# A change to a kernel

A Trainium2 kernel in raw Bass. Each change is traced through the code before it is run; then its result is given, and at the end why.

## The inputs

From the reference program:

~~~python
D_MODEL = 1024
BATCH = 1
SEQ = 256
DEPTH = 2
N_MIXERS = 2
ROPE_THETA = 500000.0
ROT_DIM = 16
Q_BLOCK = 128
NORM_EPS = 1e-6
NEG_INF = -1e30
DA_HEAD_DIM = 64
DA_V_DIM = 2 * DA_HEAD_DIM
DA_HEADS = D_MODEL // DA_V_DIM
NSA_HEAD_DIM = 64
NSA_HEADS = D_MODEL // NSA_HEAD_DIM
NSA_KV_GROUPS = 2
NSA_HEADS_PER_GROUP = NSA_HEADS // NSA_KV_GROUPS
NSA_CMP_BLOCK = 32
NSA_CMP_STRIDE = 16
NSA_CMP_HIDDEN = 4 * NSA_HEAD_DIM
NSA_SEL_BLOCK = 64
NSA_TOP_N = 16
NSA_WINDOW = 512
NSA_FORCE = 1e4
NSA_IN_DIM = NSA_HEADS * NSA_HEAD_DIM + 6 * NSA_KV_GROUPS * NSA_HEAD_DIM + 3 * NSA_HEADS
MOE_GROUPS = 4
MOE_EXPERTS_PER_GROUP = 8
MOE_EXPERTS = MOE_GROUPS * MOE_EXPERTS_PER_GROUP
MOE_TOP_K = 2
MOE_HIDDEN = D_MODEL // 4
N_MEM = 256
MLSTM_HEADS = 4
MLSTM_HEAD_DIM = D_MODEL // 16
MLSTM_WIDTH = MLSTM_HEADS * MLSTM_HEAD_DIM
MLSTM_CHUNK = 64
MLSTM_CONV = 4
CONF_CHANNELS = D_MODEL // 4
CONF_KERNEL = 31
FOX_HEADS = 8
FOX_HEAD_DIM = D_MODEL // 16
FOX_BLOCK = 128
def setup_inputs(seed=0):
    out = dict(first_inputs(seed))
    for name, value in second_inputs(seed + 1).items():
        if name != "x":
            out[name + "_2"] = value
    return out
def setup_inputs(seed=0):
    import zlib
    import numpy as np
    out = dict(_drawn_inputs(seed))
    spreads = {}
    factors = {'nsa_cmp_pos': 4.171,
     'nsa_cmp_b1': 8.0,
     'moe_b_group': 4.867,
     'moe_b_expert': 2.715,
     'mlstm_conv_b_2': 3.1,
     'mlstm_b_i_2': 64.0,
     'conf_ln_w_2': 3.873,
     'conf_ln_b_2': 2.941,
     'norm_xattn_w_2': 4.175,
     'norm_mem_w_2': 3.564,
     'norm_final_w_2': 8.416,
     'norm_ffn_w_2': 3.726}
    for name, (base, spread) in spreads.items():
        noise = np.random.default_rng([zlib.crc32(name.encode()), seed]).standard_normal(out[name].shape)
        drawn = base * np.exp(spread * noise) if base else spread * noise
        out[name] = __import__('jax').numpy.asarray(drawn.astype(out[name].dtype))
    for name, factor in factors.items():
        out[name] = (out[name] * factor).astype(out[name].dtype)
    return out
~~~

## The kernel

This version passes the check below. Parts that the changes do not touch are left out, as marked.

~~~python
import math
from contextlib import ExitStack
import numpy as np
import concourse.bass as bass
from concourse import mybir
P = 128
D = 1024
T = 256
KC = D // P
NTILE = 256
HID = 256
NEG = -1e30
# ... lines 13 to 24 left out
TAIL = 6
W2 = 17
FEW = 64
# ... lines 28 to 36 stand in the diff
ACT = mybir.ActivationFunctionType
AX = mybir.AxisListType
ROW_TILES = [
# ... lines 40 to 47 left out
for _t, _rows in enumerate(ROW_TILES):
    _at = 0
# ... lines 50 to 58 stand in the diff
    CAT[_name] = _at
    _at += _n
NCONST = _at
# ... lines 62 to 74 left out
TILE0, LIN0, OWNER = {}, {}, []
# ... lines 76 to 78 left out
    LIN0[_name] = len(OWNER)
# ... lines 80 to 102 left out
    return chunk_order(n).index((c, 1)) + 1
# ... lines 104 to 118 stand in the diff
UNITS = {"m0": 12, "m1": 12, "m2": 3 * M2}
# ... lines 120 to 140 left out
def emptied(who, lin):
    return sum(1 for w in OWNER[:lin + 1] if w == who)
def build(nc, t):
    ctx = ExitStack()
    with ctx:
# ... lines 146 to 148 left out
        def S(name):
            if name not in sems:
                sems[name] = ctx.enter_context(nc.semaphore(name))
            return sems[name]
        CON = sb("CON", [P, NCONST])
# ... lines 154 to 156 left out
        X = sb("X", [P, KC, T])
        H = sb("H", [P, KC, T])
        MEM = sb("MEM", [P, KC, T])
        BIG = sb("BIG", [P, 4 * KC, T])
        Q = BIG[:, 0:KC, :]
        K = BIG[:, KC:2 * KC, :]
        V = BIG[:, 2 * KC:3 * KC, :].rearrange("p (s c) t -> p s (c t)", s=2)
        O = BIG[:, 3 * KC:4 * KC, :]
        OTOK = O.rearrange("p (s c) t -> p s (c t)", s=2)
        YTOK = Q.rearrange("p (s c) t -> p s (c t)", s=2)
# ... lines 167 to 185 left out
        SQ = sb("SQ", [P, KC, T])
        ATT = sb("ATT", [P, 3, 2, 2, T])
        SM, PR, PN = (ATT[:, i] for i in range(3))
        PT = sb("PT", [P, 2, 2, T])
# ... lines 190 to 195 left out
        RS = sb("RS", [P, 2, T])
# ... lines 197 to 199 left out
        LAM = sb("LAM", [P, 16])
        LAMR = PN[:, 0, 0, :]
# ... lines 202 to 214 left out
        FIRST = sb("FIRST", [P, 4 * QMAX], I32)
        ITEMS = sb("ITEMS", [P, 2], I32)
# ... lines 217 to 228 left out
        PSB = [ctx.enter_context(nc.psum_tensor(f"B{i}", [P, 512], F32)) for i in range(8)]
# ... lines 230 to 236 stand in the diff
            a = CAT[name]
            return CON[0:rows, a:a + (n or dict(CONSTS)[name])]
        def col(name, i=0):
            return COLS[:, COL[name] + i:COL[name] + i + 1]
        ident = con("ident")
        def two(ap):
            return ap.rearrange("p (s t) -> p s t", s=2)
        def over2(ap):
            return ap.unsqueeze(1).to_broadcast([P, 2, T])
        causal = [con("causal")[:, 0:P], con("causal")[:, P:3 * P]]
# ... lines 247 to 292 left out
        ATTENDED = dict(STAGES)
        BEFORE, so_far = {}, (0, 0)
        for name, pairs in STAGES:
            BEFORE[name] = so_far
            so_far = (so_far[0] + len(pairs), so_far[1] + n_closed(pairs, len(pairs)))
        def outputs_of(tag, n):
            return BEFORE[tag][1] + n
# ... lines 300 to 312 left out
        NORMS = {"n0": (X, H, AG[:, 0, :], mods(0, 0)), "m0": (X, H, AG[:, 1, :], mods(0, 3)),
# ... lines 314 to 322 left out
        def nth(tag):
            return ORDER.index(tag) + 1
# ... lines 325 to 335 stand in the diff
            return (SLOT0[tag] + u) % RING
# ... lines 337 to 340 left out
            return S(f"f_in_{tag}{slot_of(tag, u)}"), (w * uses + (u // RING + 1)) * 16
# ... lines 342 to 355 stand in the diff
                kind, n = holder
                if kind == "static":
                    sp.wait_ge(S("a_used"), n + 1)
            def load_unit(name, i, src):
# ... lines 360 to 363 left out
                sp.dma_start(W[:, slot, 0:width], src).then_inc(S(f"a_in{slot}"), 16)
# ... lines 365 to 378 left out
            def load_quads(tag, src):
# ... lines 380 to 389 left out
                sp.wait_ge(S(f"f_used_{tag}"), quads * 12)
            def load_wide(tag, src):
# ... lines 392 to 394 left out
                sp.wait_ge(S("plan"), NTH[tag] + 1)
                final = sp.value_load(ITEMS[0:1, 1:2], min_val=1 + TAIL, max_val=W2 - 1)
                with sp.Fori(0, final) as before:
                    first = sp.value_load(FIRST[0:1, bass.ds(before + 1, 1)], min_val=0, max_val=3 * M2 * (E2 - 1))
# ... lines 399 to 404 stand in the diff
                sp.dma_start(RB[:, :, :].rearrange("p a b -> p (a b)"),
                             t["route_b"].to_broadcast([P, 108])).then_inc(S("rest_in"), 16)
                sp.dma_start(PB[:, :], t["pre_b"]).then_inc(S("rest_in"), 16)
                sp.dma_start(W2D[:, :, :, :].rearrange("p a b c -> p (a b c)"), t["cmp_w2"]).then_inc(S("rest_in"), 16)
            for run in RUNS:
# ... lines 410 to 413 left out
                else:
                    for name in run:
# ... lines 416 to 418 left out
                        elif name.startswith("ada"):
                            for k in range(KC):
                                load_unit(name, k, t["ada"][KC * int(name[3:]) + k])
                            if name == "ada0":
# ... lines 423 to 432 stand in the diff
                return nc.tensor.matmul(out, lhsT, rhs, start=start, stop=stop, **kw)
            pe.wait_ge(S("con_in"), 16)
            pe.wait_ge(S("rows_in"), 64)
# ... lines 436 to 449 left out
            def ada_unit(i, k):
                slot, use = USE[AT[f"ada{i}", k]]
                pe.wait_ge(S(f"a_in{slot}"), 16 * use)
                if k == 0 and i >= 1:
                    pe.wait_ge(S("ada_copied"), i)
                for j in range(4):
                    last = mm(PSB[1][BLK * j:BLK * j + BLK, :], CACT[:, k, :], W[:, slot, 512 * j:512 * j + 512],
                              k == 0, k == KC - 1)
                last.then_inc(S("a_used"), 1)
            def ada_turn(i):
                pe.wait_ge(S("ada_copied"), i + 1)
                if i >= 1:
                    pe.wait_ge(S("mods"), i)
                for b in range(4):
                    last = nc.tensor.transpose(PSB[0][:, P * b:P * b + P], ADA_ROWS[i][:, P * b:P * b + P], ident)
                last.then_inc(S("ada_cols"), 1)
            def tile(name, i, src, tokens=False, nk=KC, fresh=None, halfway=None):
                (slot, use), q = USE[AT[name, i]], LIN0[name] + i
                pe.wait_ge(S(f"a_in{slot}"), 16 * use)
                if q >= 2:
                    pe.wait_ge(S(f"lin_{OWNER[q - 2]}"), emptied(OWNER[q - 2], q - 2))
# ... lines 471 to 479 stand in the diff
                            last = mm(o, src[:, k, s * P:s * P + P], w[:, k, :], k == 0, k == nk - 1)
# ... lines 481 to 485 left out
            def linear(name, src, tokens=False, nk=KC, fresh=None):
# ... lines 487 to 496 stand in the diff
                    last = mm(PSB[3][:, 0:T], con("mean_d"), SQ[:, k, :], k == 0, k == KC - 1)
                if i == 3:
                    last.then_inc(S("mean_sq"), 1)
            def norm(tag):
                for i in range(4):
                    mean_of(tag, i)
            def rope(tag, pairs, some):
                for r in some:
                    x, ready = pairs[r]
                    pe.wait_ge(S("lin_act"), ready)
                    if r >= 2:
                        pe.wait_ge(S(f"rope_use_{tag}"), r - 1)
                    mm(PSB[4 + r % 2][:, :], con("rope"), x.rearrange("p c t -> p (c t)"), True, True).then_inc(
                        S(f"rope_mm_{tag}"), 1)
            def steps(tag):
                pairs = ATTENDED[tag]
# ... lines 513 to 533 left out
                def turn(p):
# ... lines 535 to 538 left out
                    for u in x["turns"]:
                        bank = [PSB[6], PSB[2]][u]
                        for kt, kr in enumerate(x["rows"]):
                            for qt in range(2):
                                if full(x, kt, qt):
                                    last = nc.tensor.transpose(bank[0:kr, kt * T + qt * P:kt * T + qt * P + P],
                                                               a[:, u, qt, kt * P:kt * P + kr], ident)
                    last.then_inc(S("turned"), 1)
# ... lines 547 to 554 stand in the diff
                    for kt, kr in enumerate(x["rows"]):
# ... lines 556 to 562 left out
            def attend(tag):
# ... lines 564 to 571 stand in the diff
                        scores(p + 2)
                    for i, k in ada_units(tag, p):
# ... lines 574 to 592 stand in the diff
                    if r >= 1:
                        pe.wait_ge(S("group_rms"), 2 * (GROUPED[tag] + r) - 1)
                    mm(PSB[3][:, :], con(matrix), SQ[:, 2 * r:2 * r + 2, :].rearrange("p c t -> p (c t)"),
                       True, True).then_inc(S("group_mean"), 1)
            def route(tag, small):
                pe.wait_ge(S("rest_in"), 64)
                a, w = SAT[small]
                for k in range(KC):
                    pe.wait_ge(S("normed"), filled(tag) - KC + k + 1)
                    for s in range(2):
# ... lines 603 to 612 stand in the diff
                    for s in range(2):
                        for c in range(2):
# ... lines 615 to 621 stand in the diff
                mm(PSB[3][:, sets:2 * sets], con("ones"), m0, True, False)
# ... lines 623 to 629 stand in the diff
                def gather(w):
# ... lines 631 to 638 left out
                def quad(w):
# ... lines 640 to 672 left out
                    for r in range(4):
                        if r % 2 == 0:
                            pe.wait_ge(S(f"ytk_{tag}"), w * 2 + (r // 2 + 1))
                        if r >= 2:
                            pe.wait_ge(S(f"added_{tag}"), w * 4 + (r - 1))
                        for c in range(2):
                            k = 2 * r + c
# ... lines 680 to 686 stand in the diff
                with pe.Fori(1, quads) as w:
                    quad(w)
            def moe_wide(tag):
# ... lines 690 to 799 left out
                final = many + TAIL
# ... lines 801 to 803 left out
            def ffn(tag, n):
                base = AT[tag, (0, 0)]
                def gate_up(c):
# ... lines 807 to 810 left out
                        pe.wait_ge(S(f"up_{tag}"), c - 1)
# ... lines 812 to 817 stand in the diff
                    last.then_inc(S("a_used"), 2)
                def down(c):
# ... lines 820 to 822 left out
                    for k in range(KC):
                        for s in range(2):
                            a = 1024 * s + P * k
                            last = mm(PSB[4 + k // 2][:, (k % 2) * T:(k % 2) * T + T], W[:, slot, a:a + P],
# ... lines 827 to 833 stand in the diff
                        gate_up(c + 1)
# ... lines 835 to 864 left out
            for k in range(KC):
                ada_unit(0, k)
            ada_turn(0)
# ... lines 868 to 889 stand in the diff
                tile("nsa_q", i, H)
# ... lines 891 to 901 left out
            for b in range(2):
                for kt in range(2):
# ... lines 904 to 912 stand in the diff
            pe.wait_ge(S("outputs"), outputs_of("a1", 8))
            linear("nsa_o", O)
# ... lines 915 to 917 left out
            for l in range(2):
# ... lines 919 to 921 left out
                for k in range(KC):
                    pe.wait_ge(S("normed"), filled(f"x{l}") - KC + k + 1)
# ... lines 924 to 988 left out
                def scores_of_the_first():
                    pe.wait_ge(S("lin_act"), emptied("act", LIN0[f"x_q{l}"]))
# ... lines 991 to 993 left out
                pe.wait_ge(S("lin_act"), emptied("act", LIN0[f"x_q{l}"] + 1))
# ... lines 995 to 999 left out
                pe.wait_ge(S("outputs"), outputs_of(f"xt{l}", 4))
# ... lines 1001 to 1004 left out
# ... lines 1005 to 1013 stand in the diff
                                                   H[:, 2 * r + c, s * P:s * P + P], ident)
                last.then_inc(S("y_tr"), 1)
        @block.scalar
        def _(act):
            fn = nc.scalar.activation
            def lin(name, i, out, func=ACT.Copy):
                act.wait_ge(S("a_used"), AT[name, i] + 1)
                fn(out, two(PSB[(LIN0[name] + i) % 2][:, :]), func).then_inc(S("lin_act"), 1)
            def inverse_root(out, mean, name, count):
                fn(out, mean, ACT.Ln, bias=con("eps")).then_inc(S(name), 1)
                act.wait_ge(S(name), 2 * count - 1)
                fn(out, out, ACT.Exp, scale=-0.5).then_inc(S(name), 1)
            def norm_root(tag):
                act.wait_ge(S("mean_sq"), nth(tag))
# ... lines 1028 to 1031 left out
            def norm_shift(tag):
                _, dst, _, shift = NORMS[tag]
# ... lines 1034 to 1038 left out
            def norm(tag):
                norm_root(tag)
                norm_shift(tag)
# ... lines 1042 to 1046 left out
            def ada_copy(i):
                act.wait_ge(S("a_used"), AT[f"ada{i}", KC - 1] + 1)
                if i >= 1:
                    act.wait_ge(S("ada_cols"), i)
                fn(ADA_ROWS[i], PSB[1][:, :], ACT.Copy).then_inc(S("ada_copied"), 1)
            def steps(tag):
                pairs = ATTENDED[tag]
# ... lines 1054 to 1078 left out
                def outputs(p):
                    x = pairs[p]
                    if x["outs"]:
                        act.wait_ge(S("mixed"), p0 + p + 1)
                    for u, out in enumerate(x["outs"]):
                        fn(O[:, out, :], out_bank(pairs, p, u)[:, 0:T], ACT.Copy).then_inc(S("outputs"), 1)
                return exps, transposed, outputs
# ... lines 1086 to 1113 stand in the diff
                    if r >= 1:
                        act.wait_ge(S("group_done"), GROUPED[tag] + r)
                    inverse_root(RS[:, :, :], two(PSB[3][:, :]), "group_rms", GROUPED[tag] + r + 1)
# ... lines 1117 to 1122 left out
            def tokens(tag):
                for r in range(4):
                    act.wait_ge(S("htok_mm"), 4 * NTH[tag] + r + 1)
                    fn(HTOK[:, :, r * T:(r + 1) * T], two(PSB[4 + r][:, :]), ACT.Copy).then_inc(
                        S("htok"), 1)
            def moe_quads(tag):
                tokens(tag)
                def gathered(w):
# ... lines 1131 to 1134 left out
                def quad(w):
# ... lines 1136 to 1145 left out
                    for half in range(2):
# ... lines 1147 to 1154 stand in the diff
                with act.Fori(1, quads) as w:
                    quad(w)
            def moe_wide(tag):
# ... lines 1158 to 1160 left out
                def gathered(w):
# ... lines 1162 to 1205 left out
                final = many + TAIL
                put(final)
            def ffn(tag, n):
                base = AT[tag, (0, 0)]
                for c in range(n):
                    act.wait_ge(S("a_used"), base + after_up(n, c))
# ... lines 1212 to 1217 stand in the diff
                n = sum(k for _, k in ROW_TILES[i])
# ... lines 1219 to 1221 left out
            fn(CACT[:, :, :], cols8("c").unsqueeze(2).to_broadcast([P, KC, BLK]), ACT.Silu).then_inc(S("cact"), 1)
# ... lines 1223 to 1227 left out
            fn(SIN[:, :], SM[:, 1, 0, :], ACT.Sin).then_inc(S("tables"), 1)
            fn(COS[:, :], SM[:, 0, 0, :], ACT.Sin, scale=-1.0, bias=con("halfpi")).then_inc(S("tables"), 1)
            root_tables()
            act.wait_ge(S("lam_dot"), 1)
            fn(LAM[:, 2:4], LAM[:, 0:2], ACT.Exp).then_inc(S("lam_exp"), 1)
            ada_copy(0)
# ... lines 1234 to 1239 stand in the diff
            for i in range(4):
                lin("diff_k", i, K[:, 2 * i:2 * i + 2, :])
# ... lines 1242 to 1247 stand in the diff
            root_tables()
            norm("n1")
# ... lines 1250 to 1272 left out
            for l in range(2):
# ... lines 1274 to 1300 left out
                exps, transposed, outputs = steps(f"ml{l}")
# ... lines 1302 to 1365 left out
            def link(ins):
                pool_n[0] += 1
                ins.then_inc(S("pool_done"), 1)
                pool.wait_ge(S("pool_done"), pool_n[0])
# ... lines 1370 to 1392 left out
        def _(dve):
            done = [0]
            v = nc.vector
            def link(ins):
                done[0] += 1
                ins.then_inc(S("dve_done"), 1)
                dve.wait_ge(S("dve_done"), done[0])
            def squares_of(tag, i):
                src, c = NORMS[tag][0], 2 * i
                v.tensor_tensor(SQ[:, c:c + 2, :], src[:, c:c + 2, :], src[:, c:c + 2, :],
                                ALU.mult).then_inc(S("squares"), 1)
            def norm_squares(tag):
                for i in range(4):
                    if tag in ("n0", "mem"):
                        dve.wait_ge(S("x_cp"), i + 1 if tag == "n0" else i + 5)
                    squares_of(tag, i)
            def norm_apply(tag):
                src, dst, gain, shift = NORMS[tag]
                dve.wait_ge(S("rms"), 2 * nth(tag))
                for c in range(KC):
                    ins = v.scalar_tensor_tensor(out=(dst if shift is None else SQ)[:, c, :], in0=src[:, c, :],
                                                 scalar=gain[:, c:c + 1], in1=RS[:, 0, :],
                                                 op0=ALU.mult, op1=ALU.mult)
                    ins.then_inc(S("normed" if shift is None else "scaled"), 1)
                if shift is None:
                    dve.wait_ge(S("normed"), filled(tag))
            def norm(tag):
                norm_squares(tag)
                norm_apply(tag)
            def ada_take(i):
                dve.wait_ge(S("ada_cols"), i + 1)
                by_tile = lambda ap: ap.rearrange("p (j b) -> p j b", j=4)
                at = COL["ada_b"] + 16 * i
                ins = v.tensor_tensor(by_tile(MODS[:, 16 * i:16 * i + 16]),
                                      PSB[0][:, :].rearrange("p (b j r) -> p j b r", b=4, j=4)[:, :, :, 0],
                                      by_tile(COLS[:, at:at + 16]), ALU.add)
                ins.then_inc(S("mods"), 1)
                dve.wait_ge(S("mods"), i + 1)
                for part, gain in ((1, 0), (4, 1), (7, 2), (10, 3)):
                    if part // 2 == i:
                        link(v.scalar_tensor_tensor(out=AG[:, gain, :], in0=MODS[:, part * KC:part * KC + KC], scalar=1.0,
                                                    in1=cols8("norm_g", gain), op0=ALU.add, op1=ALU.mult))
# ... lines 1435 to 1440 left out
            def steps(tag):
                pairs = ATTENDED[tag]
# ... lines 1443 to 1485 left out
                            link(v.tensor_tensor(f, f, con("cmp_valid").unsqueeze(1).to_broadcast([P, 2, 2]), ALU.mult))
# ... lines 1487 to 1498 left out
            def attend(tag):
                pairs = ATTENDED[tag]
                front, back = steps(tag)
                def fronts(p):
                    for q in range(len(pairs)):
                        held = q - 1 if q and pairs[q - 1]["kind"] == "ml" else q - 2
                        if max(held, -1) == p:
# ... lines 1506 to 1528 stand in the diff
                if gate is None:
                    ins = v.tensor_tensor(X[:, 2 * i:2 * i + 2, :], two(bank[:, :]), X[:, 2 * i:2 * i + 2, :],
                                          ALU.add)
                else:
                    for s in range(2):
                        c = 2 * i + s
                        ins = v.scalar_tensor_tensor(out=X[:, c, :], in0=bank[:, s * T:s * T + T],
                                                     scalar=gate[:, c:c + 1], in1=X[:, c, :],
# ... lines 1537 to 1543 stand in the diff
                                    O[:, 2 * r:2 * r + 2, :], ALU.mult).then_inc(S("group_sq"), 1)
            def first_max(x, mx, n, hot, tmp, low):
# ... lines 1546 to 1551 left out
                link(v.tensor_tensor(hot[:, :, 0:n], tmp[:, :, 0:n],
                                     low.unsqueeze(2).to_broadcast([P, 2, n]), ALU.is_equal))
            def route(tag, k, w):
                v.memset(IPOS[:, :, :], -1.0)
                v.memset(IWT[:, :, :], 0.0)
                dve.wait_ge(S("rl"), NTH[tag] + 1)
                dve.wait_ge(S("rest_in"), 64)
                for s in range(2):
                    ins = v.tensor_tensor(LG[:, s, 0:w], LOGITS[s][:, 0:w], RB[:, k, 0:w], ALU.add)
                link(ins)
                ne = E2 if tag == "m2" else E1
# ... lines 1563 to 1615 left out
            def moe_quads(tag, gate):
                cnt, own, upto, before, left = (WRK4[:, 32 * i:32 * i + 32] for i in range(5))
# ... lines 1618 to 1640 left out
                    link(v.tensor_scalar(steps, con("iota")[:, 0:7], float(BLK), float(BLK), ALU.mult, ALU.add))
# ... lines 1642 to 1644 left out
                    link(v.tensor_tensor_scan(upto, own, con("zero")[:, 0:E1], 0.0, ALU.add, ALU.add))
                    link(v.tensor_tensor(before, upto, own, ALU.subtract))
                    link(v.tensor_tensor(sq[0], con("iota")[:, 0:XTRA].unsqueeze(2).to_broadcast([P, XTRA, E1]),
                                         by_item(before), ALU.subtract))
# ... lines 1649 to 1660 left out
                    link(v.tensor_tensor(sq[2], sq[1], by_item(con("iota")[:, 0:E1]), ALU.mult))
                    link(v.tensor_reduce(left[:, 0:XTRA], sq[2], AX.X, ALU.add))
                    v.tensor_scalar(FIRST[:, 0:E1], con("iota")[:, 0:E1], 3.0, None, ALU.mult)
                    v.tensor_scalar(FIRST[:, E1:E1 + XTRA], left[:, 0:XTRA], 3.0, None, ALU.mult)
                    link(v.tensor_scalar(steps[:, 0:4], con("iota")[:, 0:4], 4.0, None, ALU.mult))
# ... lines 1666 to 1693 left out
            def moe_wide(tag):
# ... lines 1695 to 1700 left out
                        ins = v.tensor_scalar(PICK[:, s, :], con("iota"), IPOS[:, s, at], None, ALU.is_equal)
# ... lines 1702 to 1732 left out
                        v.tensor_scalar(by_block(full), con("iota")[:, 0:3].unsqueeze(2).to_broadcast([P, 3, sets]),
                                        float(CAP), None, ALU.mult)
# ... lines 1735 to 1742 left out
                        link(v.tensor_tensor_scan(upto, big, con("zero")[:, 0:CANDS], 0.0, ALU.add, ALU.add))
                        link(v.tensor_tensor_scan(rest, small, con("zero")[:, 0:CANDS], 0.0, ALU.add, ALU.add))
# ... lines 1745 to 1773 left out
                        link(v.tensor_tensor(hot, con("iota")[:, 0:wmax].unsqueeze(2).to_broadcast([P, wmax, CANDS]),
                                             by_item(place), ALU.is_equal))
# ... lines 1776 to 1785 left out
                        link(v.tensor_copy(by_block(rest), each(con("iota")[:, 0:sets])))
# ... lines 1787 to 1843 left out
                    item(many + (p + 1), big, many + p, p == 0 or TAIL_BIG[p - 1])
# ... lines 1845 to 1851 stand in the diff
                    dve.wait_ge(S(f"silu_{tag}"), c + 1)
                    if c >= 2:
                        dve.wait_ge(S("a_used"), base + after_down(n, c - 2))
                    v.tensor_tensor(A2[:, c % 2, :, :], A1[:, c % 2, :, :], two(PSB[2 * (c % 2) + 1][:, :]),
# ... lines 1856 to 1864 stand in the diff
            norm_squares("n0")
            dve.wait_ge(S("small_in"), 32)
            link(v.tensor_copy(SM[:, 0, 1, :], SM[:, 0, 0, :].bitcast(I32)))
            link(v.tensor_scalar(SM[:, 1, 0, :], SM[:, 0, 1, :], con("invfreq"), None, ALU.mult))
# ... lines 1869 to 1877 left out
            v.tensor_scalar(SM[:, 1, 0, :], SM[:, 1, 0, :], 3.141592, -3.141592, ALU.min, ALU.max).then_inc(
# ... lines 1879 to 1892 left out
            v.tensor_scalar(LAM[:, 5:6], col("subln"), 1.0 - lam_init, None, ALU.mult)
# ... lines 1894 to 1899 stand in the diff
                v.tensor_tensor(MEM[:, c, :], MEM[:, c, :], RS[:, 1, :], ALU.mult).then_inc(S("normed"), 1)
            dve.wait_ge(S("normed"), filled("mem"))
# ... lines 1902 to 1920 stand in the diff
                for g in range(2):
# ... lines 1922 to 1927 left out
                v.tensor_copy(z[:, :, 30:32], COLS[:, COL["cmp_pos"] + 16 * kv:COL["cmp_pos"] + 16 * kv + 16]
                              .unsqueeze(2).to_broadcast([P, 16, 2])).then_inc(S("cmpz"), 1)
# ... lines 1930 to 1946 left out
            route("m1", 1, 36)
# ... lines 1948 to 1954 stand in the diff
                dve.wait_ge(S("pre"), l + 1)
                dve.wait_ge(S("pre_zero"), 1)
                dve.wait_ge(S("rest_in"), 64)
                z = PRE[:, 1:3, :]
                for r, rows in enumerate((4, 4, 8)):
                    ins = v.tensor_scalar(PRE[0:rows, r, :], PRE[0:rows, r, :], PB[0:rows, 3 * l + r:3 * l + r + 1], None,
                                          ALU.add)
# ... lines 1962 to 1967 left out
                zero = con("zero", rows=8)
# ... lines 1969 to 2036 left out
# ... lines 2037 to 2043 stand in the diff
    c["ident"][i, i] = 1.0
# ... lines 2045 to 2085 left out
def lay_out(x):
# ... lines 2087 to 2091 left out
    rows = {"ada_b": r(x["ada_b"]), "c": r(x["c"]), "cmp_b1": r(x["nsa_cmp_b1"]), "subln": r(x["diff_subln_g"]),
# ... lines 2093 to 2150 left out
~~~

## The check

Each version is built for the chip and then run in the instruction-level simulator with its race detector on. The run must end, and the outputs must be finite and agree with the reference within bounds. A version can fail by a data race, a semaphore race, a deadlock, NaN or inf, wrong values, a read of memory that it has not written, or a refusal by the build. The simulator fills memory that was never written with NaN and refuses most reads of bytes that still belong to an earlier tile. The race detector takes semaphore waits and drains, with what follows from them, as order. Queue order serves between TensorE's matmuls and transposes, except in the row-tile case below; on another engine it does not order a compute instruction's write after an earlier compute instruction's read, whatever the distance. It also counts as data races, when nothing orders them, two engines on one PSUM bank and 32-partition quadrant, reads included; two matmuls from different row tiles of one tiling mode into one bank and quadrant; and two Pool instructions in which different Q7 cores both read or both write the same 16 partitions, the cores being counted from each operand's start partition. A wait on an engine's compute instruction covers its earlier compute instructions. Most reads of SBUF or PSUM bytes last written under another tensor's name are refused, padding included.

## Change 1, to the kernel above

~~~diff
--- before.py
+++ after.py
@@ -28,9 +28,7 @@
 CANDS = 3 * E2
 NFREE = 2048
 SETS_ADA = 2 * 6 * D // NFREE
-ADA_IN = {"a0": [(1, -2, 2), (1, -1, 4), (1, 0, 6), (1, 1, 8), (2, 3, 3), (2, 4, 6), (2, 5, 8)],
-          "a1": [(4, j - 2, j + 1) for j in range(8)] + [(5, j + 8, j + 1) for j in range(8)]}
-ADA_ROUTE = {"normed": (0, 3), "tokens": (3, 5), "counts": (5, 7), "gathered": (7, 8)}
+ADA_IN = {"a0": (4, {1: 0, 2: 2, 3: 4}), "a1": (1, {4: 0, 5: 9})}
 F32 = mybir.dt.float32
 I32 = mybir.dt.int32
 ALU = mybir.AluOpType
@@ -50,9 +48,10 @@
     for _name, _n in _rows:
         COL[_name] = _t * P + _at
         _at += _n
-CONSTS = [("ident", P), ("mean_d", P), ("mean_128", P), ("mean_64", P), ("mean_256", P),
-          ("rope", P), ("causal", 3 * P), ("zero", 2 * P), ("cmp_mask", 32), ("cmp_valid", 2),
-          ("iota", 96), ("tri", P), ("ones", P), ("invfreq", 1), ("eps", 1), ("halfpi", 1), ("sel", 8 * P)]
+CONSTS = [("ident", P), ("mean_d", P), ("invfreq", 1), ("eps", 1), ("halfpi", 1), ("mean_128", P), ("mean_64", P),
+          ("mean_256", P), ("rope", P), ("causal", 3 * P), ("zero", 2 * P), ("cmp_mask", 32), ("cmp_valid", 2),
+          ("iota", 96), ("tri", P), ("ones", P), ("sel", 8 * P)]
+NFIRST = 2 * P + 3
 CAT = {}
 _at = 0
 for _name, _n in CONSTS:
@@ -104,15 +103,12 @@
 def after_down(n, c):
     return chunk_order(n).index((c, 2)) + 1
 def ada_units(tag, j):
-    out, done = [], {}
-    for i, step, upto in ADA_IN.get(tag, []):
-        if step == j:
-            out += [(i, k) for k in range(done.get(i, 0), upto)]
-        done[i] = upto
-    return out
+    per, first = ADA_IN.get(tag, (1, {}))
+    return [(i, per * (j - j0) + r) for i, j0 in first.items() for r in range(per) if 0 <= j - j0 < KC // per]
 def ada_ended(tag, j):
-    return [i for i, step, upto in ADA_IN.get(tag, []) if step == j and upto == KC]
-RUNS = [("ada0", "diff_q", "diff_k", "diff_v", "ada1", "ada2", "diff_o", "ada3"), "m0",
+    per, first = ADA_IN.get(tag, (1, {}))
+    return [i for i, j0 in first.items() if j == j0 + KC // per - 1]
+RUNS = [("ada0", "diff_q", "diff_k", "diff_v", "ada1", "ada2", "ada3", "diff_o"), "m0",
         ("nsa_kv", "nsa_q", "cmp", "ada4", "ada5", "nsa_o"), "m1",
         ("mix_in0", "x_v0", "x_k0", "mix_o0", "x_q0", "x_o0", "d0", "mix_in1", "x_v1", "x_k1", "mix_o1", "x_q1",
          "x_o1"), "m2"]
@@ -230,7 +226,6 @@
         OBANK = [PSB[7], PSB[3]]
         LOGITS = [PSB[2], PSB[0]]
         MLMASK = [b[:, T:2 * T] for b in OBANK]
-        HEADSQ = [b[:, T:2 * T] for b in OBANK]
         TAIL_BIG = [False, True, False, True, False, False]
         LNMEAN, LNVAR = PSB[7][:, T:2 * T], PSB[3][:, T:2 * T]
         def con(name, n=None, rows=P):
@@ -325,11 +320,11 @@
         def filled(tag):
             return KC * (FILLED.index(tag) + 1)
         BEFORE_NORM = {"diff_o": "m0", "nsa_o": "m1", "mix_o0": "xa0", "x_o0": "d0", "mix_o1": "xa1", "x_o1": "m2"}
-        GROUPED = {"gm0": KC, "gm1": KC + 1}
+        GROUPED = {"g0": 0, "gm0": 4, "gm1": 5}
         def shifted(tag):
             return KC * sum(1 for n in ORDER[:nth(tag) - 1] if NORMS[n][3] is not None)
         SQF = SQ[:, :, :].rearrange("p c t -> p (c t)")
-        ADA_ROWS = [PT[:, 0, :, :].rearrange("p a t -> p (a t)") if i in (0, 3) else SQF[:, 0:512] for i in range(SETS_ADA)]
+        ADA_ROWS = [PT[:, 0, :, :].rearrange("p a t -> p (a t)")] + [SQF[:, 0:512]] * (SETS_ADA - 1)
         RAW = SQF[:, 0:4 * 260].rearrange("p (c t) -> p c t", c=4)
         CPAD = SQF[:, 1040:1040 + 2 * 286].rearrange("p (c t) -> p c t", c=2)
         def slot_of(tag, u):
@@ -342,14 +337,9 @@
         block = ctx.enter_context(nc.Block())
         @block.sync
         def _(sp):
-            sp.dma_start(CON[:, :], t["consts"]).then_inc(S("con_in"), 16)
-            for i in range(4):
-                n = sum(k for _, k in ROW_TILES[i])
-                sp.dma_start(SQ[0:n, i, 0:P], t[f"rows{i}"]).then_inc(S("rows_in"), 16)
+            sp.dma_start(CON[:, 0:NFIRST], t["consts"][:, 0:NFIRST]).then_inc(S("con_in"), 16)
             sp.dma_start(BIG[:, 16:24, :].rearrange("p (s c) t -> p s (c t)", s=2),
                          t["x"].rearrange("(s p) d -> p s d", p=P)).then_inc(S("x_in"), 16)
-            sp.dma_start(LAMR, t["lam"].to_broadcast([P, 256])).then_inc(S("small_in"), 16)
-            sp.dma_start(SM[:, 0, 0, :].bitcast(I32), t["pos"].to_broadcast([P, T])).then_inc(S("small_in"), 16)
             def wait_free(holder):
                 if holder is None:
                     return
@@ -399,6 +389,7 @@
                     for u, (c, part) in enumerate(order):
                         load_item(tag, before + 1, u, src[bass.ds(first + (3 * c + part), 1)].rearrange("a p n -> p (a n)"))
             def load_rest():
+                sp.dma_start(CON[:, NFIRST:], t["consts"][:, NFIRST:]).then_inc(S("con_in"), 16)
                 sp.dma_start(BIG[:, 24:32, :].rearrange("p (s c) t -> p s (c t)", s=2),
                              t["mem"].rearrange("(s p) d -> p s d", p=P)).then_inc(S("mem_in"), 16)
                 sp.dma_start(SMW[:, :], t["small"]).then_inc(S("rest_in"), 16)
@@ -423,10 +414,11 @@
                                 load_rest()
                         else:
                             load_group(name)
-            sp.wait_ge(S("y_out"), 4)
-            sp.dma_start(t["out"].rearrange("(s p) d -> p s d", p=P),
-                         BIG[:, 0:8, :].rearrange("p (s c) t -> p s (c t)", s=2)).then_inc(S("out_done"), 16)
-            sp.wait_ge(S("out_done"), 16)
+            for r in range(4):
+                sp.wait_ge(S("y_out"), r + 1)
+                sp.dma_start(t["out"].rearrange("(s p) d -> p s d", p=P)[:, :, r * T:(r + 1) * T],
+                             YTOK[:, :, r * T:(r + 1) * T]).then_inc(S("out_done"), 16)
+            sp.wait_ge(S("out_done"), 64)
         @block.tensor
         def _(pe):
             def mm(out, lhsT, rhs, start, stop, **kw):
@@ -471,9 +463,7 @@
                 w = W[:, slot, 0:nk * NTILE].rearrange("p (k n) -> p k n", k=nk)
                 for s in range(2):
                     for k in range(nk):
-                        if fresh == "heads" and s == 0:
-                            pe.wait_ge(S("group_done"), k + 1)
-                        elif fresh and s == 0:
+                        if fresh and s == 0:
                             pe.wait_ge(S("normed"), filled(fresh) - KC + k + 1)
                         o = PSB[q % 2][:, s * T:s * T + T]
                         if tokens:
@@ -487,10 +477,16 @@
                 after = BEFORE_NORM.get(name)
                 for i in range(NTILES[name]):
                     tile(name, i, src, tokens, nk, fresh if i == 0 else None)
-                    if after and i:
-                        mean_of(after, i - 1)
+                    if after and i == 3:
+                        mean_along(after, 2)
                 if after:
-                    mean_of(after, 3)
+                    mean_along(after, 3)
+            def mean_along(tag, i):
+                pe.wait_ge(S("squares"), 4 * (nth(tag) - 1) + i + 1)
+                for k in ((0, 1) if i == 2 else (6, 7)):
+                    last = mm(PSB[3][:, 0:T], con("mean_d"), SQ[:, k, :], k == 0, k == 7)
+                if i == 3:
+                    last.then_inc(S("mean_sq"), 1)
             def mean_of(tag, i):
                 pe.wait_ge(S("squares"), 4 * (nth(tag) - 1) + i + 1)
                 for k in (2 * i, 2 * i + 1):
@@ -547,8 +543,6 @@
                 def mix(p):
                     x = pairs[p]
                     pe.wait_ge(S("turned_out"), p0 + p + 1)
-                    if tag == "a0" and p >= 2:
-                        pe.wait_ge(S("group_rms"), 2 * (p - 2) + 1)
                     before = (n_closed(pairs, p - 1) if p else 0) + max(1, len(x["outs"])) - 2
                     if x["first"] and before >= 1:
                         pe.wait_ge(S("outputs"), o0 + before)
@@ -564,8 +558,6 @@
                 scores, turn, mix = steps(tag)
                 n = len(ATTENDED[tag])
                 scores(0)
-                for i, k in ada_units(tag, -1):
-                    ada_unit(i, k)
                 scores(1)
                 for p in range(n):
                     if p + 2 < n:
@@ -574,19 +566,10 @@
                         ada_unit(i, k)
                     for i in ada_ended(tag, p - 2):
                         ada_turn(i)
-                    if tag == "a0" and p >= 2:
-                        head_mean(p - 2)
                     if p:
                         mix(p - 1)
                     turn(p)
-                if tag == "a0":
-                    head_mean(n - 2)
                 mix(n - 1)
-                if tag == "a0":
-                    head_mean(n - 1)
-            def head_mean(h):
-                pe.wait_ge(S("group_sq"), h + 1)
-                mm(HEADSQ[h % 2], con("mean_128"), SQ[:, 2 + h % 4, :], True, True).then_inc(S("group_mean"), 1)
             def group_mean(tag, matrix, n):
                 for r in range(n):
                     pe.wait_ge(S("group_sq"), GROUPED[tag] + r + 1)
@@ -603,10 +586,6 @@
                         last = mm(LOGITS[s][:, 0:w], H[:, k, s * P:s * P + P],
                                   SMW[:, a + k * w:a + k * w + w], k == 0, k == KC - 1)
                 last.then_inc(S("rl"), 1)
-            def ada_route(tag, point):
-                if tag == "m0":
-                    for k in range(*ADA_ROUTE[point]):
-                        ada_unit(3, k)
             def tokens_and_counts(tag):
                 sets = SETS[tag]
                 for r in range(4):
@@ -615,7 +594,6 @@
                             last = nc.tensor.transpose(PSB[4 + r][:, s * T + c * P:s * T + c * P + P],
                                                        H[:, 2 * r + c, s * P:s * P + P], ident)
                     last.then_inc(S("htok_mm"), 1)
-                ada_route(tag, "tokens")
                 pe.wait_ge(S("mask"), NTH[tag] + 1)
                 m0, m1 = MASK[:, 0, 0:sets], MASK[:, 1, 0:sets]
                 mm(PSB[3][:, 0:sets], con("tri"), m0, True, True)
@@ -623,7 +601,6 @@
                 mm(PSB[3][:, sets:2 * sets], con("tri"), m1, False, True)
                 mm(PSB[3][:, 2 * sets:3 * sets], con("ones"), m0, True, False)
                 mm(PSB[3][:, 2 * sets:3 * sets], con("ones"), m1, False, True).then_inc(S("count"), 1)
-                ada_route(tag, "counts")
                 pe.wait_ge(S("htok"), 4 * NTH[tag] + 4)
             def moe_quads(tag):
                 tokens_and_counts(tag)
@@ -680,7 +657,6 @@
                             last = mm(PSB[7 - r % 2][:, c * T:c * T + T], YTK4[:, k * P:k * P + P], PUT4, True, True)
                         last.then_inc(S(f"spread_{tag}"), 1)
                 gather(0)
-                ada_route(tag, "gathered")
                 quad(0)
                 pe.wait_ge(S("plan"), NTH[tag] + 1)
                 quads = pe.value_load(ITEMS[0:1, 0:1], min_val=QUADS, max_val=QMAX)
@@ -812,6 +788,8 @@
                     for half in range(2):
                         for s in range(2):
                             for k in range(KC):
+                                if c == 0 and half == 0 and s == 0:
+                                    pe.wait_ge(S("normed"), filled(tag) - KC + k + 1)
                                 a = 512 * (k % 4) + 256 * half + P * s
                                 last = mm(PSB[2 * (c % 2) + half][:, s * T:s * T + T],
                                           W[:, units[k // 4][0], a:a + P], H[:, k, :], k == 0, k == KC - 1)
@@ -827,7 +805,6 @@
                                       A2[:, c % 2, s, :], c == 0 and k % 2 == 0 and s == 0, False,
                                       skip_group_check=True)
                     last.then_inc(S("a_used"), 1)
-                pe.wait_ge(S("normed"), filled(tag))
                 gate_up(0)
                 for c in range(n):
                     if c + 1 < n:
@@ -868,22 +845,21 @@
             pe.wait_ge(S("mem_in"), 16)
             for r in range(4, 8):
                 turn_in(r)
+            pe.wait_ge(S("con_in"), 32)
             linear("diff_q", H, fresh="n0")
             norm("mem")
             linear("diff_k", H)
             for i in range(4):
                 tile("diff_v", i, H, tokens=True)
                 rope("r0", rope_pairs(0), (2 * i, 2 * i + 1))
+            pe.wait_ge(S("rope_use_r0"), 8)
             pe.wait_ge(S("lin_act"), emptied("act", LIN0["diff_v"] + 3))
-            for i, k in ada_units("a0", -2):
-                ada_unit(i, k)
-            pe.wait_ge(S("rope_use_r0"), 8)
             attend("a0")
-            linear("diff_o", O, fresh="heads")
-            ada_route("m0", "normed")
+            group_mean("g0", "mean_128", 4)
+            pe.wait_ge(S("group_done"), 4)
+            linear("diff_o", O)
             route("m0", "route0")
             moe_quads("m0")
-            ada_turn(3)
             norm("n1")
             linear("nsa_kv", H, fresh="n1")
             for i in range(4):
@@ -904,9 +880,6 @@
                     last = nc.tensor.transpose(PSB[7][:, (2 * b + kt) * P:(2 * b + kt) * P + P],
                                                K[:, 3 + 2 * b, kt * P:kt * P + P], ident)
             last.then_inc(S("kvt_mm"), 1)
-            pe.wait_ge(S("lin_act"), emptied("act", LIN0["nsa_q"] + 3))
-            for i, k in ada_units("a1", -2):
-                ada_unit(i, k)
             pe.wait_ge(S("cmp_kv"), 2)
             pe.wait_ge(S("kvt"), 1)
             attend("a1")
@@ -1005,9 +978,13 @@
                 else:
                     route(tag, "route2")
                     moe_wide(tag)
-            norm("y")
-            pe.wait_ge(S("normed"), filled("y"))
+            for j, i in enumerate((0, 2, 1, 3)):
+                pe.wait_ge(S("squares"), 4 * (nth("y") - 1) + j + 1)
+                for k in (2 * i, 2 * i + 1):
+                    last = mm(PSB[3][:, 0:T], con("mean_d"), SQ[:, k, :], k == 0, k == KC - 1)
+            last.then_inc(S("mean_sq"), 1)
             for r in range(4):
+                pe.wait_ge(S("normed"), filled("y") - KC + 2 * r + 2)
                 for s in range(2):
                     for c in range(2):
                         last = nc.tensor.transpose(PSB[4 + r][:, s * T + c * P:s * T + c * P + P],
@@ -1086,28 +1063,16 @@
             def attend(tag):
                 pairs = ATTENDED[tag]
                 exps, transposed, outputs = steps(tag)
-                n = len(pairs)
                 exps(0)
-                for p in range(n):
-                    if p + 1 < n:
+                for p in range(len(pairs)):
+                    if p + 1 < len(pairs):
                         exps(p + 1)
                     for i in ada_ended(tag, p):
                         ada_copy(i)
-                    if tag == "a0" and p >= 2:
-                        head_root(p - 2)
                     transposed(p)
                     if p:
                         outputs(p - 1)
-                if tag == "a0":
-                    head_root(n - 2)
-                outputs(n - 1)
-                if tag == "a0":
-                    head_root(n - 1)
-            def head_root(h):
-                act.wait_ge(S("group_mean"), h + 1)
-                if h >= 2:
-                    act.wait_ge(S("group_done"), h - 1)
-                inverse_root(RS[:, h % 2, :], HEADSQ[h % 2], "group_rms", h + 1)
+                outputs(len(pairs) - 1)
             def group_mean(tag, n):
                 for r in range(n):
                     act.wait_ge(S("group_mean"), GROUPED[tag] + r + 1)
@@ -1147,8 +1112,6 @@
                         fn(YTK4[:, 512 * half:512 * half + 512], PSB[4 + half][:, :], ACT.Copy).then_inc(
                             S(f"ytk_{tag}"), 1)
                 gathered(0)
-                if tag == "m0":
-                    ada_copy(3)
                 quad(0)
                 act.wait_ge(S("plan"), NTH[tag] + 1)
                 quads = act.value_load(ITEMS[0:1, 0:1], min_val=QUADS, max_val=QMAX)
@@ -1212,6 +1175,11 @@
                     if c >= 2:
                         act.wait_ge(S(f"up_{tag}"), c - 1)
                     fn(A1[:, c % 2, :, :], two(PSB[2 * (c % 2)][:, :]), ACT.Silu).then_inc(S(f"silu_{tag}"), 1)
+            for i in range(4):
+                n = sum(k for _, k in ROW_TILES[i])
+                act.dma_start(SQ[0:n, i, 0:P], t[f"rows{i}"]).then_inc(S("rows_in"), 16)
+            act.dma_start(LAMR, t["lam"].to_broadcast([P, 256])).then_inc(S("small_in"), 16)
+            act.dma_start(SM[:, 0, 0, :].bitcast(I32), t["pos"].to_broadcast([P, T])).then_inc(S("small_in"), 16)
             act.wait_ge(S("con_in"), 16)
             act.wait_ge(S("cols_mm"), 1)
             for i in range(4):
@@ -1234,6 +1202,7 @@
             norm_shift("n0")
             for r in range(4, 8):
                 copy_in(r)
+            act.wait_ge(S("con_in"), 32)
             for i in range(4):
                 lin("diff_q", i, Q[:, 2 * i:2 * i + 2, :])
             norm_root("mem")
@@ -1242,6 +1211,7 @@
             for i in range(4):
                 lin("diff_v", i, V[:, :, i * NTILE:(i + 1) * NTILE])
             attend("a0")
+            group_mean("g0", 4)
             norm("m0")
             route("m0")
             moe_quads("m0")
@@ -1506,23 +1476,10 @@
                             front(q)
                 fronts(-1)
                 for p in range(len(pairs)):
-                    if tag == "a0" and p >= 2:
-                        head_square(p - 2)
-                    if tag == "a0" and p >= 3:
-                        head_scale(p - 3)
                     back(p)
                     fronts(p)
                     for i in ada_ended(tag, p - 2):
                         ada_take(i)
-            def head_square(h):
-                dve.wait_ge(S("outputs"), outputs_of("a0", h + 1))
-                if h >= 4:
-                    dve.wait_ge(S("group_mean"), h - 3)
-                v.tensor_tensor(SQ[:, 2 + h % 4, :], O[:, h, :], O[:, h, :], ALU.mult).then_inc(S("group_sq"), 1)
-            def head_scale(h):
-                dve.wait_ge(S("group_rms"), 2 * (h + 1))
-                v.scalar_tensor_tensor(out=O[:, h, :], in0=O[:, h, :], scalar=LAM[:, 5:6], in1=RS[:, h % 2, :],
-                                       op0=ALU.mult, op1=ALU.mult).then_inc(S("group_done"), 1)
             def residual(name, i, gate=None):
                 dve.wait_ge(S("a_used"), AT[name, i] + 1)
                 bank = PSB[(LIN0[name] + i) % 2]
@@ -1537,7 +1494,13 @@
                                                      op0=ALU.mult, op1=ALU.add)
                 ins.then_inc(S("lin_dve"), 1)
                 dve.wait_ge(S("lin_dve"), emptied("dve", LIN0[name] + i))
-                squares_of(BEFORE_NORM[name], i)
+                tag, c = BEFORE_NORM[name], 2 * i
+                if i in (0, 3):
+                    squares_of(tag, i)
+                else:
+                    link(v.tensor_tensor(SQ[:, c:c + 2, :], X[:, c:c + 2, :], X[:, c:c + 2, :], ALU.mult))
+                    dve.wait_ge(S("squares"), 4 * (nth(tag) - 1) + i)
+                    v.tensor_tensor(SQ[:, 0:2, :], SQ[:, 0:2, :], SQ[:, c:c + 2, :], ALU.add).then_inc(S("squares"), 1)
             def group_squares(tag, n):
                 for r in range(n):
                     v.tensor_tensor(SQ[:, 2 * r:2 * r + 2, :], O[:, 2 * r:2 * r + 2, :],
@@ -1845,7 +1808,9 @@
                 final = many + TAIL
                 for r in range(2):
                     added(final, r)
-                dve.wait_ge(S(f"added_{tag}"), final * 4 + 4)
+                    dve.wait_ge(S(f"added_{tag}"), final * 4 + (2 * r + 2))
+                    squares_of("y", r)
+                    squares_of("y", r + 2)
             def ffn(tag, n):
                 base = AT[tag, (0, 0)]
                 for c in range(n):
@@ -1856,9 +1821,9 @@
                                     ALU.mult).then_inc(S(f"up_{tag}"), 1)
                 dve.wait_ge(S("a_used"), base + after_down(n, n - 1))
                 for b in range(4):
-                    ins = v.tensor_tensor(X[:, 2 * b:2 * b + 2, :], two(PSB[4 + b][:, :]),
-                                          X[:, 2 * b:2 * b + 2, :], ALU.add)
-                link(ins)
+                    link(v.tensor_tensor(X[:, 2 * b:2 * b + 2, :], two(PSB[4 + b][:, :]),
+                                         X[:, 2 * b:2 * b + 2, :], ALU.add))
+                    squares_of("x1", b)
             dve.wait_ge(S("con_in"), 16)
             dve.wait_ge(S("rows_in"), 64)
             dve.wait_ge(S("cols_mm"), 1)
@@ -1894,6 +1859,7 @@
             ada_take(0)
             norm_apply("n0")
             dve.wait_ge(S("normed"), filled("n0"))
+            dve.wait_ge(S("con_in"), 32)
             norm_squares("mem")
             dve.wait_ge(S("rms"), 2 * nth("mem"))
             for c in range(KC):
@@ -1902,19 +1868,21 @@
             dve.wait_ge(S("tables"), 2)
             rope("r0", rope_pairs(0))
             attend("a0")
-            head_square(KC - 2)
-            head_scale(KC - 3)
-            head_square(KC - 1)
-            head_scale(KC - 2)
-            head_scale(KC - 1)
+            dve.wait_ge(S("outputs"), outputs_of("a0", 8))
+            group_squares("g0", 4)
+            for r in range(4):
+                dve.wait_ge(S("group_rms"), 2 * (r + 1))
+                for s in range(2):
+                    c = 2 * r + s
+                    ins = v.scalar_tensor_tensor(out=O[:, c, :], in0=O[:, c, :], scalar=LAM[:, 5:6],
+                                                 in1=RS[:, s, :], op0=ALU.mult, op1=ALU.mult)
+                ins.then_inc(S("group_done"), 1)
             for i in range(4):
                 residual("diff_o", i, mods(0, 2))
             norm_apply("m0")
             route("m0", 0, 36)
             moe_quads("m0", mods(0, 5))
-            norm_squares("n1")
-            ada_take(3)
-            norm_apply("n1")
+            norm("n1")
             dve.wait_ge(S("lin_act"), emptied("act", LIN0["nsa_kv"]))
             for kv in range(2):
                 z = CMPZ[:, kv].rearrange("p a t -> p (a t)").rearrange("p (m n) -> p m n", m=16)
@@ -1948,7 +1916,9 @@
             moe_quads("m1", mods(1, 5))
             norm("f1")
             for l in range(2):
-                norm(f"x{l}")
+                if l == 0:
+                    norm_squares("x0")
+                norm_apply(f"x{l}")
                 v.memset(RAW[:, :, 0:3], 0.0).then_inc(S("pads"), 1)
                 v.memset(CPAD[:, :, 0:30], 0.0).then_inc(S("pads"), 1)
                 dve.wait_ge(S("pads"), 2 * l + 2)
@@ -2037,7 +2007,7 @@
                 else:
                     route(tag, 2, E2)
                     moe_wide(tag)
-            norm("y")
+            norm_apply("y")
 def constants():
     c = {n: np.zeros((P, k), np.float32) for n, k in CONSTS}
     i = np.arange(P)
~~~

### Trace

1. The hunks, in order:
- `ADA_IN` becomes a rate and a start per set, and `ada_units`/`ada_ended` are recomputed. `ada3` moves ahead of `diff_o` in `RUNS`.
- `CONSTS` is reordered with `NFIRST`. The `CON` load is split in two on `con_in`.
- `HEADSQ` goes. `GROUPED` gets `g0: 0, gm0: 4, gm1: 5`. `ADA_ROWS` sets 1 to 5 use `SQF[:, 0:512]`.
- The rows, `lam` and `pos` loads move to the ACT queue.
- The output DMA is split in four by `y_out`.
- `tile` loses "heads". `mean_along` joins `linear`, reading SQ chunks 0, 1, 6, 7.
- Per-head RMS (PE, ACT, DVE) is replaced by `group_mean("g0")`. `ada_route` goes.
- `ffn` waits on `normed` chunk by chunk. `y` and `x1` squares are produced early, and `y` transposes wait chunk by chunk.
- `residual` sums squares into `SQ[:, 0:2]`.

2. Constants. `ident` and `mean_d` take 256 columns, and `invfreq`, `eps`, `halfpi` take 3: 259 = `NFIRST`. Early uses visible before the 32 waits are `ident`, `mean_d`, `invfreq`, `eps`, `halfpi`. PE waits 32 before `linear("diff_q")`, ahead of `rope`; ACT waits before the `diff_q` copies; DVE waits before the `mem` squares. `root_tables` and the Pool block are left out. Nothing printed reads the second part early.

3. Can the two DMAs on `con_in` mix under a wait for 16? The Trainium skill's DMA page warns that two in-flight DMAs sharing a semaphore can fill each other's count. The second is issued in `load_rest`, after eight `ada0` unit loads. If the W ring has fewer than eight slots, a load passes through `sp.wait_ge(S("a_used"), n + 1)`. PE increments `a_used` only after its own `con_in` wait, so the first DMA has then landed. The ring size is left out, so this remains a possible semaphore race.

4. Set timing in a0, rate 4. Set 1 runs at p=0,1, set 2 at 2,3, set 3 at 4,5. `ada_ended` gives 1, 3, 5. ACT copies at p=1,3,5; PE turns and DVE takes fall at p=3,5,7, inside the eight pairs. `ada_unit(2,0)` at p=2 waits `ada_copied` 2, from ACT p=1. `ada_copy(2)` needs `ada_cols` 2, from PE p=3, whose turn needs only `ada_copied` 2 and `mods` 1. `ada_turn(3)` at p=7 waits `mods` 3, from DVE p=5. No cycle. `RUNS` has the same order as consumption.

5. Set timing in a1. Set 4 runs j=0..7. Set 5 runs j=9..16, so its turn and take come at p=18. The old one ended at 15 and was taken at 17, so the passing code has at least 18 pairs; 19 are needed now. The pair list is left out. Sixteen heads in pairs over three branches would be 24, but no printed line fixes it.
The removed `lin_act` wait guarded bank 1 before set 4. PE now passes `cmp_kv`, `kvt` and the ropes first; the rope helper waits `lin_act`, though its nsa calls are unseen.

6. `SQ` under the ada rows. ACT writes `SQF[:, 0:512]` for sets 1 to 3; DVE's `ada_take(3)` waits `ada_cols` 4 before `group_squares("g0", 4)` writes SQ. PE's turn reads are finished then. Banks 0 and 1 are free for `diff_o`, because PE waits `group_done` 4, which follows `ada_take(3)` on DVE, and `ada_turn(3)` had waited `ada_copied` 4.

7. g0 counts. r=0: `group_sq` 1, mean 1, `group_rms` 1 and 2, `group_done` 1. r=1: PE waits `group_rms` 1, so bank 3 has been read by Ln; ACT waits `group_done` 1 before rewriting RS. r=3 ends at `group_rms` 8 and `group_done` 4. gm0 continues at 5 and gm1 at 6, as the table says. O is squared before it is scaled in place: `group_rms` 2(r+1) implies `group_sq` r+1. Bank 3's earlier O reader is closed by `outputs` 8.

8. Residual squares, base b = 4(nth-1). i=0 writes `SQ[0:2]`, squares b+1. i=1: `link` finishes chunk 2:4, the wait on b+1 covers the accumulator, and the add gives b+2. i=2 gives b+3 likewise. i=3 writes 6:8, b+4. PE reads 0, 1 after b+3 with start at k=0, and 6, 7 after b+4 with stop at 7. The sum over eight chunks is whole. PE runs `mean_along(after, 2)` after tile 3, whose issue does not need it. The later overwrite of `SQ` in `norm_apply` waits `rms`, past b+4, so DVE's own reads are closed too.

9. `ffn`: each `X` add is linked, then squared for x1; the l=1 pass calls only `norm_apply`, so squares stay at four per norm. PE's x1 mean overwrites bank 3, last read by DVE's up product before those squares. In `gate_up(0)` the k-th matmul waits for the k-th `normed`, and the first also orders banks 0 and 1 after the residuals.

10. `y`: DVE emits squares 0, 2, 1, 3 and PE takes the same order; start at k=0 comes first and stop at k=7 last. The waits are `final*4+2` and `+4`, two additions per `added` call. Which chunks `added(final, 0)` covers is left out; the order 0, 2 fits it only if they are those. Transposes wait `normed` 2r+2, and DVE increments it in chunk order. Is a quarter of `YTOK` stored too soon? The tail of ACT is left out, but DVE ends at `norm_apply("y")` and Pool has no PSUM access by the skill's PSUM page, so ACT fills the quarters, one `y_out` each by the old total of 4.

11. Weighing: every printed count closes. The riskiest new accesses are the shared `con_in` of step 3, closed by the `a_used` wait only for a short ring, and the a1 pair count of step 5. Neither is certain. The forecast is a pass, with a semaphore race as the main alternative.

Verdict before the run: it passes the check (chance of passing: 62 in 100).

### Result

The version failed with a semaphore race.

~~~text
SemaphoreRace: SP (I-62) increments semaphore 100:con_in from 16 to 32 and is not ordered after DVE (I-12456)'s wait for it >= 16, which can be met by SP (I-52) (incremented it to 16) and also by this update: on hardware the wait may pass after either.
~~~

## Trying a fix

Step 3 found this fault: SP I-62 is the `CON[:, NFIRST:]` load in `load_rest`, I-52 the first load, and DVE I-12456 waits for 16. The repair makes SP wait for `con_in` 16 before I-62, which covers every engine's wait for 16.

~~~diff
--- before.py
+++ after.py
@@ -390,4 +390,5 @@
                         load_item(tag, before + 1, u, src[bass.ds(first + (3 * c + part), 1)].rearrange("a p n -> p (a n)"))
             def load_rest():
+                sp.wait_ge(S("con_in"), 16)
                 sp.dma_start(CON[:, NFIRST:], t["consts"][:, NFIRST:]).then_inc(S("con_in"), 16)
                 sp.dma_start(BIG[:, 24:32, :].rearrange("p (s c) t -> p s (c t)", s=2),
~~~

The update from 16 to 32 now follows the completed first load, the only increment that a wait for 16 counts. SP waits on a load it has already issued, so no deadlock arises, and no count changes. The remaining risk is a second fault hidden so far: the a1 pair count, a left-out early use of a late constant, or `SQ` reuse around the early `y` squares. A pass is more likely than not. Chance of passing: 69 in 100.

The patched version passed the check.

The pass confirms that the added wait orders the second load after the landing of the first; the patched version was not run on a chip. It cures the fault and keeps the split. Its price is that SP issues nothing after the `ada0` units until the first load has landed. A separate semaphore for the second load, with the three printed waits for 32 changed to match, would avoid that wait.

## Why change 1 failed

An increment that a wait does not count is safe when it is ordered after that wait, or after the increments which the wait counted. One of the two is enough, and the message reports that the first is missing; the failed run shows that the second was missing too. Before the change `con_in` had a single printed increment of 16, so no later one could meet a wait for 16.

On a chip the DMA page of the Trainium skill says two in-flight DMAs on one semaphore can fill a count early, since engines finish independently. That would let an engine read constants that have not landed, if both loads are in flight. Had a ring wait made SP wait for PE, which itself waits for `con_in` 16, the first load would have landed and a wait for 16 would be harmless. The ring size is not printed; that the check failed makes such a wait unlikely. Chip harm was not tested.

The trace in hindsight. Step 3 found the right semaphore and pair of loads, and its condition was sound: a wait on `a_used` before the second load would order that load after the landing of the first, which is enough for every engine's wait for 16. The failed run shows that no such order held, so the ring likely has at least eight slots. Step 11 left this open and still forecast a pass; with the ring size left out, nothing printed supplied the order, and that deserved more weight. Step 5 also left a pair count open, which the patched version keeps unchanged, so it was no fault in the simulator.

To carry over. When a semaphore gets a further increment, as when one DMA is split into two, check that the second increment is ordered after the first one has landed, or else after the wait of every engine that waits for the first value. An order after one engine's wait helps the others if that wait itself proves that the first DMA has landed.
